# A change to a kernel

A Trainium2 kernel in Tile for eight cores. Each change is traced through the code before it is run; then its result is given, and at the end why.

## The inputs

From the reference program:

~~~python
D_MODEL = 1024
BATCH = 1
SEQ = 1024
DEPTH = 2
GRID_W = 64
CTX_LEN = 256
N_MIXERS = 4
MIX_CONV = 0
MIX_POOL = 1
MIX_MLA = 2
MIX_CHUNK = 3
BRANCH = D_MODEL
EPS = 1e-6
CONV_WIDTH = 31
POOL_WINDOWS = (2, 4, 8, 16)
POOL_GROUP = BRANCH // len(POOL_WINDOWS)
MLA_HEADS = D_MODEL // 128
MLA_NOPE = 128
MLA_ROPE = 64
MLA_V = 128
MLA_Q_RANK = 3 * D_MODEL // 8
MLA_KV_RANK = D_MODEL // 4
MLA_KVC = MLA_KV_RANK + MLA_ROPE
MLA_SCALE = (MLA_NOPE + MLA_ROPE) ** -0.5
ROPE_THETA = 10000.0
Q_BLOCK = 128
CHUNK = 128
CHUNK_GROUPS = 8
CHUNK_GC = BRANCH // CHUNK_GROUPS
kernel_name = 'hybrid_interleaved_diffusion_block'
_drawn_inputs = setup_float32
def setup_float32(seed: int = 0) -> dict:
    key = jax.random.key(0)
    ks = iter(jax.random.split(key, 40))
    def nrm(shape, s):
        return jax.random.normal(next(ks), shape, jnp.float32) * s
    nA, nB, nC, nD = (_n_layers_of(k) for k in range(N_MIXERS))
    D, E = D_MODEL, BRANCH
    HQK = MLA_HEADS * (MLA_NOPE + MLA_ROPE)
    HKV = MLA_HEADS * (MLA_NOPE + MLA_V)
    HV = MLA_HEADS * MLA_V
    return {
        'x': nrm((BATCH, SEQ, D), 1.0),
        'c': nrm((BATCH, D), 1.0),
        'ctx': nrm((BATCH, CTX_LEN, D), 1.0),
        'c_ctx': nrm((D,), 1.0),
        'norm_g': 1.0 + nrm((DEPTH, D), 0.05),
        'w_mod': nrm((DEPTH, D, 3 * D), 0.5 * D ** -0.5),
        'b_mod': nrm((DEPTH, 3 * D), 0.01),
        'cv_w_in': nrm((nA, D, 3 * E), D ** -0.5),
        'cv_dw': nrm((nA, CONV_WIDTH, E), CONV_WIDTH ** -0.5),
        'cv_db': nrm((nA, E), 0.01),
        'cv_ln_g': 1.0 + nrm((nA, E), 0.05),
        'cv_ln_b': nrm((nA, E), 0.01),
        'cv_w_out': nrm((nA, E, D), E ** -0.5),
        'pl_w_in': nrm((nB, D, 2 * E), D ** -0.5),
        'pl_w_grp': nrm((nB, len(POOL_WINDOWS), POOL_GROUP, POOL_GROUP), POOL_GROUP ** -0.5),
        'pl_scale': 1.0 + nrm((nB, E), 0.05),
        'pl_w_out': nrm((nB, E, D), E ** -0.5),
        'ml_w_in': nrm((nC, D, MLA_KVC + MLA_Q_RANK + HV), D ** -0.5),
        'ml_q_norm': 1.0 + nrm((nC, MLA_Q_RANK), 0.05),
        'ml_kv_norm': 1.0 + nrm((nC, MLA_KV_RANK), 0.05),
        'ml_w_uq': nrm((nC, MLA_Q_RANK, HQK), MLA_Q_RANK ** -0.5),
        'ml_w_ukv': nrm((nC, MLA_KV_RANK, HKV), MLA_KV_RANK ** -0.5),
        'ml_nope_norm': 1.0 + nrm((nC, 2, MLA_NOPE), 0.05),
        'ml_rope_norm': 1.0 + nrm((nC, 2, MLA_ROPE), 0.05),
        'ml_w_out': nrm((nC, HV, D), HV ** -0.5),
        'ch_w_in': nrm((nD, D, 3 * E), D ** -0.5),
        'ch_ln_g': 1.0 + nrm((nD, E), 0.05),
        'ch_ln_b': nrm((nD, E), 0.01),
        'ch_w_s': nrm((nD, CHUNK_GROUPS, CHUNK, CHUNK), CHUNK ** -0.5),
        'ch_b_s': 1.0 + nrm((nD, CHUNK, CHUNK_GROUPS), 0.05),
        'ch_w_out': nrm((nD, E, D), E ** -0.5),
    }
def setup_float32(seed=0):
    import zlib
    import numpy as np
    out = dict(_drawn_inputs(seed))
    spreads = {}
    factors = {'norm_g': 3.738,
     'b_mod': 6.801,
     'cv_db': 8.0,
     'cv_ln_g': 8.0,
     'cv_ln_b': 33.185,
     'pl_scale': 6.262}
    for name, (base, spread) in spreads.items():
        noise = np.random.default_rng([zlib.crc32(name.encode()), seed]).standard_normal(out[name].shape)
        drawn = base * np.exp(spread * noise) if base else spread * noise
        out[name] = jnp.asarray(drawn.astype(out[name].dtype))
    for name, factor in factors.items():
        out[name] = (out[name] * factor).astype(out[name].dtype)
    return out
def setup_inputs():
    return {k: jnp.asarray(v).astype(jnp.bfloat16) for k, v in setup_float32(0).items()}
~~~

## The kernel

This version passes the check below.

~~~python
import numpy as np
import ml_dtypes
import concourse.bass as bass
from concourse import mybir
from concourse.libnrt import PhysicalAddress, get_dma_mask_from_physical, logical_to_physical_core_id
BF = mybir.dt.bfloat16
F32 = mybir.dt.float32
ACT = mybir.ActivationFunctionType
ALU = mybir.AluOpType
AX = ("core_a", "core_b", "hbm")
EPS = 1e-6
P = 128
H = 144
def input_shard_spec():
    return {
        "x": (None, AX, None),
        "w_mod": (None, None, AX),
        "b_mod": (None, AX),
        "cv_dw": (None, None, AX),
        "cv_db": (None, AX),
    }
def _consts():
    bf = ml_dtypes.bfloat16
    cm = np.zeros((P, 256), np.float32)
    cm[:, :P] = np.eye(P)
    cm[np.arange(P), P + np.arange(P) % 32] = 1
    L = 1024
    tab = np.zeros((8, P, 544), np.float32)
    for core in range(8):
        t = core * P + np.arange(P)
        for g in range(4):
            h = 1 << g
            tab[core, :, g * P:(g + 1) * P] = 1.0 / (np.minimum(t + h, L) - np.maximum(t - h, 0))
        for w in range(2):
            i = core * P - 8 + 16 * w + np.arange(P)
            tab[core, :, 512 + w] = (i >= 0) & (i < L)
        for i in range(8):
            if core > 0:
                tab[core, (core - 1) * 16 + 8 + i, 514 + i] = 1
            if core < 7:
                tab[core, (core + 1) * 16 + i, 522 + i] = 1
    return cm.astype(bf), tab.reshape(8 * P, 544).astype(bf)
def kernel(tc, ins, outs):
    nc = tc.nc
    out = outs[0]
    cm_np, tab_np = _consts()
    cm_d = nc.inline_tensor(cm_np, name="cmask")
    tab_d = nc.inline_tensor(tab_np, name="ctab")
    G8 = [list(range(8))]
    V, S, T, PL = nc.vector, nc.scalar, nc.tensor, nc.gpsimd
    dma = nc.sync.dma_start
    dma2 = nc.scalar.dma_start
    pools = [tc.tile_pool(name="sb", bufs=1), tc.tile_pool(name="ps", bufs=8, space=bass.MemoryType.PSUM)]
    sb, pp = [p.__enter__() for p in pools]
    def st(shape, dt=BF, name=None, tag=None):
        return sb.tile(shape, dt, name=name, tag=tag or name)
    def ps(dt=F32, name="psb"):
        return pp.tile([P, 512 if dt == F32 else 1024], dt, name=name, tag="ps")
    def after(a, b, sync=False):
        cls = mybir.DependencyClass.Sync if sync else mybir.DependencyClass.NoSync
        tc.add_manual_dep(a.ins, b.ins.name, mybir.DependencyInfo(cls, mybir.DependencyReason.DATA), reason="order")
        return a
    vrc = st([8, P], BF, "vrc")
    vra = st([22, P], BF, "vra")
    cm = st([P, 256], BF, "cm")
    xo = st([P, 1024], BF, "xo")
    wm = [st([P, 8, 384], BF, f"wm{i}") for i in range(2)]
    wmr = [ins["w_mod"][i].rearrange("(k p) n -> p k n", p=P) for i in range(2)]
    dma(out=xo[:], in_=ins["x"][0])
    dma2(out=cm[:], in_=cm_d[:, :])
    dma(out=wm[0][:], in_=wmr[0])
    dma(out=vrc[:], in_=ins["c"][0].rearrange("(k p) -> k p", p=P))
    ident = cm[:, 0:P]
    mask = cm[:, P:P + 32]
    ones = st([P, P], BF, "ones")
    V.memset(ones[:], 1.0)
    onesf = st([P, P], F32, "onesf")
    PL.memset(onesf[:], 1.0)
    nhalf = st([P, 2], F32, "nhalf")
    V.memset(nhalf[:], -0.5)
    warm = st([P, 1], BF, "warm")
    S.activation(warm[:], ones[:, 0:1], ACT.Silu)
    dma(out=vra[0:16, :], in_=ins["norm_g"][:, :].rearrange("a (k p) -> (a k) p", p=P))
    dma(out=vra[16:22, :], in_=ins["b_mod"][:, :].rearrange("a (m p) -> (a m) p", p=P))
    xe = st([16, 1024], BF, "xe")
    pid = nc.sync.partition_id()
    w0 = st([P, 8, 3, P], BF, "w0")
    wi = ins["cv_w_in"][0].rearrange("(k p) n -> p k n", p=P)
    def load_w0(j):
        return dma(out=w0[:, :, j, :], in_=wi[:, :, bass.ds(pid * P + j * 1024, P)])
    load_w0(1)
    dma(out=xe[0:8, :], in_=ins["x"][0, 0:8, :])
    dma(out=xe[8:16, :], in_=ins["x"][0, 120:128, :])
    vrb = st([32, P], BF, "vrb")
    PL.memset(vrb[:], 0.0)
    dwr = st([31, P], BF, "dwr")
    dma(out=dwr[:], in_=ins["cv_dw"][0])
    dma(out=vrb[0:8, :], in_=ins["cv_ln_g"][0].rearrange("(k p) -> k p", p=P))
    dma(out=vrb[8:16, :], in_=ins["cv_ln_b"][0].rearrange("(k p) -> k p", p=P))
    dma(out=vrb[24:25, :], in_=ins["cv_db"][:, :])
    marks = st([P, 16], BF, "marks")
    nmark = [0]
    def mark():
        n = nmark[0]
        nmark[0] += 1
        return after(PL.memset(marks[0:1, n:n + 1], 0.0), cc.last_trigger)
    xg = [st([P, 8, 2, P], BF, f"xg{i}") for i in range(4)]
    modg = [st([P, 8, 3], F32, f"modg{i}") for i in range(2)]
    edg = st([P, 1024], BF, "edg")
    sgr = st([P, 8, H], BF, "sgr")
    yrx = st([P, 8, H + 4], BF, "yrx")
    V.memset(yrx[:], 1.0)
    yr = yrx[:, :, 2:H + 2]
    shared = xg + modg + [edg, sgr, yrx]
    ctx = tc.collective(replica_groups=G8, shared_outs=[t[:] for t in shared], sems=len(shared) + 4)
    cc = ctx.__enter__()
    sem = {id(t): s for t, s in zip(shared, cc.sems)}
    fsem = cc.sems[len(shared):]
    def gather(dst, src, pat):
        inc = cc.remote_dma_broadcast_einops(dst[:], src, remote_sem=sem[id(dst)], repeat=pat)
        cc.wait_inc(sem[id(dst)], inc, acquire=[dst[:]])
        return mark()
    def a2a(dst, src_tile):
        src = src_tile[:]
        src = bass.AP(src.tensor, src.offset, [list(src.ap[0]), [P, 8], [1, H]])
        view = dst[:, :, 2:H + 2] if dst is yrx else dst[:]
        inc = cc.remote_dma_broadcast_einops(view, src, remote_sem=sem[id(dst)],
                                             rearrange="R p S f -> S p R f")
        cc.wait_inc(sem[id(dst)], inc, acquire=[dst[:]])
        return mark()
    def spin(n, src, dep=None, w=512):
        pj = ps(F32, "pj")
        for _ in range(n):
            r = T.matmul(pj[:, 0:w], ident, src, start=True, stop=True)
            if dep is not None:
                after(r, dep)
        return r
    ss2 = st([P, 2], F32, "ss2")
    ssx = st([P, 1], F32, "ssx")
    junk = st([P, 512], BF, "junk")
    junk2 = st([P, 512], BF, "junk2")
    S.activation(junk[:], xo[:, 0:512], ACT.Square, accum_out=ss2[:, 0:1])
    V.scalar_tensor_tensor(junk2[:], xo[:, 512:1024], 1.0, xo[:, 512:1024], ALU.mult, ALU.mult, accum_out=ss2[:, 1:2])
    V.tensor_tensor(ssx[:], ss2[:, 0:1], ss2[:, 1:2], ALU.add)
    rx = st([P, 1], F32, "rx")
    V.tensor_scalar(rx[:], ssx[:], 1.0 / 1024, EPS, ALU.mult, ALU.add)
    PL.tensor_tensor(rx[:], rx[:], nhalf[:, 0:1], ALU.pow)
    xh = st([P, 1024], BF, "xh")
    xs = st([P, 8, P], BF, "xs")
    def send_x(i):
        c = slice(256 * i, 256 * i + 256)
        V.tensor_scalar(xh[:, c], xo[:, c], rx[:], None, ALU.mult)
        tp = ps(BF, "tp")
        for j in range(2):
            T.transpose(tp[:, j * P:(j + 1) * P], xh[:, (2 * i + j) * P:(2 * i + j + 1) * P], ident)
        (S.copy if i == 1 else V.tensor_copy)(xs[:, 2 * i:2 * i + 2, :].rearrange("p k f -> p (k f)"), tp[:, 0:256])
        return gather(xg[i], xs[:, 2 * i:2 * i + 2, :], "R p k f -> S p R k f")
    cp0 = send_x(0)
    tv = ps(BF, "tv")
    T.transpose(tv[:, 0:8], vrc[:, :], ident[0:8, 0:8])
    vecc = st([P, 8], F32, "vecc")
    V.tensor_copy(vecc[:], tv[:, 0:8])
    tva = ps(BF, "tva")
    lasttva = T.transpose(tva[:, 0:22], vra[:, :], ident[0:22, 0:22])
    sc_ = st([P, 8], BF, "silc")
    vec = st([P, 22], F32, "vec")
    V.tensor_copy(vec[:], tva[:, 0:22])
    silc = S.activation(sc_[:], vecc[:], ACT.Silu)
    mods = [st([P, 3], F32, f"mods{i}") for i in range(2)]
    def mod(i, dep=None, vdep=None):
        pm = ps(F32, "pm")
        for m in range(3):
            for k in range(8):
                r = T.matmul(pm[:, m:m + 1], wm[i][:, k, m * P:(m + 1) * P], sc_[:, k:k + 1], start=k == 0, stop=k == 7)
                if m == 0 and k == 7:
                    pm1 = r
                if dep is not None:
                    after(r, dep)
        m = V.tensor_tensor(mods[i][:], pm[:, 0:3], vec[:, 16 + 3 * i:19 + 3 * i], ALU.add)
        if vdep is not None:
            after(m, vdep)
        gather(modg[i], mods[i][:], "R p m -> S p R m")
        return r, pm1
    def mod_vec(i, dep=None):
        A = st([P, 8], F32, f"A{i}")
        mg = modg[i][:].rearrange("p r m -> p (r m)")
        a = V.scalar_tensor_tensor(A[:], mg[:, 8:16], 1.0, vec[:, 8 * i:8 + 8 * i], ALU.add, ALU.mult)
        if dep is not None:
            after(a, dep)
        return A, mg[:, 0:8], mg[:, 16:24]
    pmm, pm1 = mod(0)
    A0, sh0, gt0 = mod_vec(0)
    after(load_w0(0), pmm, True)
    send_x(1)
    send_x(2)
    cp3 = send_x(3)
    gather(edg, xe[:], "R p f -> S (R p) f")
    after(load_w0(2), cp3, True)
    xT = st([P, 8, H], BF, "xT")
    tp = ps(BF, "tp")
    for k in range(8):
        lasttp = T.transpose(tp[:, k * P:(k + 1) * P], xo[:, k * P:(k + 1) * P], ident)
    pdw = ps(F32, "pdw")
    for p in range(4):
        for j in range(4):
            m = T.matmul(pdw[32 * p:32 * p + 32, 8 * j:8 * j + 8], dwr[:, 32 * j:32 * j + 32], ident[0:31, p:32:4],
                         start=True, stop=True, tile_position=(0, 32 * p), skip_group_check=True)
            after(m, lasttp)
    lasttp = spin(1, xo[:, 0:256], m, 256)
    S.copy(xT[:, :, 8:136], tp[:, :].rearrange("p (k f) -> p k f", k=8))
    after(dma(out=wm[1][:], in_=wmr[1]), cp3, True)
    tab = st([P, 544], BF, "tab")
    after(dma(out=tab[:], in_=tab_d[bass.ds(pid * P, P), :]), cp3, True)
    sel = tab[:, 514:530]
    wo0 = st([P, 8, 1024], BF, "wo0")
    wo1 = st([P, 8, 1024], BF, "wo1")
    wpl = st([P, 8, 2048], BF, "wpl")
    wgrp = st([P, 4, 2, 256], BF, "wgrp")
    plr = st([8, P], BF, "plr")
    wo0r = ins["cv_w_out"][0].rearrange("(k p) n -> p k n", p=P)
    wo1r = ins["pl_w_out"][0].rearrange("(k p) n -> p k n", p=P)
    wplr = ins["pl_w_in"][0].rearrange("(k p) n -> p k n", p=P)
    for hh in range(2):
        s4 = slice(4 * hh, 4 * hh + 4)
        after(dma(out=wo0[:, s4, :], in_=wo0r[:, s4, :]), cp3, True)
    after(dma(out=plr[:], in_=ins["pl_scale"][0].rearrange("(k p) -> k p", p=P)), cp3, True)
    after(dma(out=wpl[:, 0:2, 0:1024], in_=wplr[:, 0:2, 0:1024]), cp3, True)
    sh0b = st([P, 8], BF, "sh0b")
    V.tensor_copy(sh0b[:], sh0)
    w0s = st([P, 3, 8, P], BF, "w0s")
    def scale_w0(j, k0=0, k1=8, dep=None):
        for k in range(k0, k1):
            w = V.tensor_scalar(w0s[:, j, k, :], w0[:, k, j, :], A0[:, k:k + 1], None, ALU.mult)
            if j == 2:
                after(w, dep or bacp)
        return w
    bias0 = st([P, 3], F32, "bias0")
    scale_w0(1)
    lasts0 = scale_w0(0)
    onw = st([P, 512], BF, "onw")
    PL.memset(onw[:], 1.0)
    pin = [[ps(F32, "pin") for _ in range(2)] for _ in range(2)]
    def inproj(acc, j, h, i, last=True):
        r = None
        for kk in range(2):
            k = 2 * i + kk
            r = T.matmul(acc[:, :], w0s[:, j, k, :], xg[i][:, 4 * h:4 * h + 4, kk, :], start=k == 0, stop=last and k == 7)
        return r
    def inproj_h(h, i):
        inproj(pin[h][1], 1, h, i)
        r = inproj(pin[h][0], 0, h, i, False)
        if i == 3:
            r = T.matmul(pin[h][0][:, :], dba[:], onw[:], start=False, stop=True)
        return r
    pb0 = ps(F32, "pb0")
    def bias_mm(n, j, dep):
        for k in range(8):
            m = T.matmul(pb0[:, n:n + 1], w0[:, k, j, :], sh0b[:, k:k + 1], start=k == 0, stop=k == 7, skip_group_check=True)
            after(m, dep)
        return m
    for h in range(2):
        r = after(inproj(pin[h][1], 1, h, 0), lasttp)
    tvb = ps(BF, "tvb")
    after(T.transpose(tvb[:, 0:32], vrb[:, :], ident[0:32, 0:32]), r)
    pinb = bias_mm(0, 1, r)
    for h in range(2):
        pin0 = inproj(pin[h][0], 0, h, 0, False)
    pin1 = bias_mm(2, 0, pin0)
    for i in (1, 2):
        for h in range(2):
            inproj_h(h, i)
    V.tensor_scalar(bias0[:, 0:1], pb0[:, 0:1], 0.5, None, ALU.mult)
    V.tensor_copy(bias0[:, 2:3], pb0[:, 2:3])
    dba = st([P, P], BF, "dba")
    bacp = V.tensor_scalar(dba[:], ident, bias0[:, 2:3], None, ALU.mult)
    vecb = st([P, 32], F32, "vecb")
    V.tensor_copy(vecb[:], tvb[:, 0:32])
    lng, lnb, db = vecb[:, 0:8], vecb[:, 8:16], vecb[:, 24:25]
    dwt = st([P, 4, 8], BF, "dwt")
    S.copy(dwt[:].rearrange("p j q -> p (j q)"), pdw[:, 0:32])
    w4 = st([P, 4, 8, 32], BF, "w4")
    for j in range(4):
        after(V.tensor_tensor(w4[:, j], dwt[:, j, :].unsqueeze(2).broadcast_to([P, 8, 32]),
                              mask.unsqueeze(1).broadcast_to([P, 8, 32]), ALU.mult), lasts0)
    scale_w0(2, 0, 4)
    inproj_h(0, 3)
    lastb1 = inproj(pin[1][1], 1, 1, 3)
    YW = 1024 + 32
    y4 = st([P, 4, YW], BF, "y4")
    PL.memset(y4[:, :, 0:16], 0.0)
    PL.memset(y4[:, :, 1024:YW], 0.0)
    th = st([P, 1024], BF, "th")
    ygp = st([P, 4 + 1024 + 8], BF, "ygp")
    PL.memset(ygp[:, 0:4], 0.0)
    PL.memset(ygp[:, 1028:1036], 0.0)
    sgp = st([P, 1024 + 16], BF, "sgp")
    ycp = st([P, 1024 + 16], BF, "ycp")
    for t in (sgp, ycp):
        PL.memset(t[:, 0:8], 0.0)
        PL.memset(t[:, 1032:1040], 0.0)
    def glu(h):
        sl = slice(512 * h, 512 * h + 512)
        a = S.activation(th[:, sl], pin[h][1][:, :], ACT.Tanh, scale=0.5, bias=bias0[:, 0:1])
        d = V.scalar_tensor_tensor(ygp[:, 4 + 512 * h:516 + 512 * h], th[:, sl], 1.0, pin[h][0][:, :], ALU.add, ALU.mult)
        return a, d
    def rep_mm(acc, j, n0, off, n):
        for p in range(4):
            rows = slice(0, P) if n < 512 else slice(32 * j, 32 * j + 32)
            m = T.matmul(acc[32 * p:32 * p + 32, n0:n0 + n], ident[rows, 32 * j:32 * j + 32], ygp[rows, off + p:off + p + n],
                         start=True, stop=True, tile_position=(rows.start, 32 * p), skip_group_check=True)
            after(m, order[0])
        return m
    pgc = {}
    def gmm(h, ks, dep):
        if h not in pgc:
            pgc[h] = ps(F32, "pgc")
        for k in ks:
            m = T.matmul(pgc[h][:, :], w0s[:, 2, k, :], xg[k // 2][:, 4 * h:4 * h + 4, k % 2, :], start=k == 0, stop=k == 7)
            after(m, dep)
        return m
    def gact(h):
        return after(S.activation(sgp[:, 8 + 512 * h:520 + 512 * h], pgc[h][:, :], ACT.Silu, bias=bias0[:, 1:2]), lastcp)
    def evict(h, pys, plan, adep, vdep):
        for j in range(4):
            dst = y4[:, j, 12 + 512 * h:524 + 512 * h]
            if plan[j] == "A":
                adep = after(S.copy(dst, pys[j][:, :]), adep)
            else:
                vdep = after(V.tensor_copy(dst, pys[j][:, :]), vdep)
        return adep, vdep
    order = [gmm(0, range(2), lastb1)]
    _, lastd = glu(0)
    pys = [ps(F32, "py") for _ in range(4)]
    for j in range(4):
        lastrep = rep_mm(pys[j], j, 0, 1, 512)
    for kk in range(2):
        after(T.matmul(pin[1][0][:, :], w0s[:, 0, 6 + kk, :], xg[3][:, 4:8, kk, :], start=False, stop=False), lastrep)
    lastab = after(T.matmul(pin[1][0][:, :], dba[:], onw[:], start=False, stop=True), lastrep)
    bias_mm(1, 2, lastab)
    lasta, d1 = glu(1)
    lastcp, lastd = evict(0, pys, "AAAV", lasta, lastd)
    after(d1, lastd)
    order[0] = gmm(0, range(2, 3), lastab)
    order[0], _ = mod(1, order[0], d1)
    pys = [ps(F32, "py") for _ in range(4)]
    for j in range(4):
        lastrep = rep_mm(pys[j], j, 0, 513, 512)
    lastcp, lastd = evict(1, pys, "VAVA", lastcp, d1)
    order[0] = lastrep
    for c0, cn in ((0, 480), (480, 272), (752, 272)):
        pc = ps(F32, "pc")
        for q in range(8):
            for j in range(4):
                lastc = T.matmul(pc[32 * j:32 * j + 32, 0:cn], w4[:, j, q, :], y4[:, j, c0 + 4 * q:c0 + 4 * q + cn],
                                 start=q == 0, stop=q == 7, tile_position=(0, 32 * j))
                after(lastc, order[0])
        if c0 == 0:
            py = ps(F32, "py")
            order[0] = lastc
            for j in range(4):
                order[0] = rep_mm(py, j, 4 * j, 1025, 4)
            lastd = after(V.tensor_copy(y4[:, :, 1036:1040], py[:, 0:16].rearrange("p (j c) -> p j c", j=4)), lastd)
            lastd = after(V.tensor_copy(bias0[:, 1:2], pb0[:, 1:2]), lastd)
            scale_w0(2, 4, 8, lastd)
        if c0 == 480:
            yev = V.tensor_scalar(ycp[:, 8 + c0:8 + c0 + cn], pc[:, 0:cn], 0.5, db, ALU.mult, ALU.add)
        else:
            S.activation(ycp[:, 8 + c0:8 + c0 + cn], pc[:, 0:cn], ACT.Identity, scale=0.5, bias=db)
    evm = a2a(yrx, ycp)
    gmm(0, range(3, 8), lastc)
    gact(0)
    g1m = gmm(1, range(4), lastc)
    gt1 = modg[1][:].rearrange("p r m -> p (r m)")[:, 16:24]
    dgt = st([P, 8, P], BF, "dgt")
    after(V.tensor_tensor(dgt[:], ident.unsqueeze(1).broadcast_to([P, 8, P]), gt1.unsqueeze(2).broadcast_to([P, 8, P]), ALU.mult), yev)
    gtb = st([P, 1024], BF, "gtb")
    idA, idB = ident, cm[:, 112:128]
    def gram(pq, src, k):
        a, b = src[:, k, 0:P], src[:, k, 16:H]
        T.matmul(pq[:, 0:P], a, a, start=k == 0, stop=k == 7, skip_group_check=True)
        return T.matmul(pq[:, P:H], b, src[:, k, P:H], start=False, stop=k == 7, skip_group_check=True)
    ids = st([P, P], BF, "ids")
    after(V.tensor_scalar(ids[:], ident, 1.0 / 1024, None, ALU.mult), lasts0)
    def diag_of(pq, dst, add):
        V.scalar_tensor_tensor(junk[:, P:H], pq[:, P:H], 1024 * add, ids[:, 112:128], ALU.add, ALU.mult, accum_out=dst[:, 1:2])
        V.scalar_tensor_tensor(junk[:, 0:P], pq[:, 0:P], 1024 * add, ids[:], ALU.add, ALU.mult, accum_out=dst[:, 0:1])
    val = st([P, 2], F32, "val")
    after(V.tensor_copy(val[:], tab[:, 512:514]), yev)
    def spread(col, dt, name, dep=None, vdep=None, adep=None):
        d = st([P, H], dt, name)
        v = V.tensor_scalar(d[:, 0:P], idA, col[:, 0:1], None, ALU.mult)
        if vdep is not None:
            after(v, vdep)
        if adep is None:
            PL.tensor_scalar(d[:, P:H], idB, col[:, 1:2], None, ALU.mult)
        else:
            after(S.activation(d[:, P:H], idB, ACT.Copy, scale=col[:, 1:2]), adep)
        pb = ps(F32, "pb")
        r = T.matmul(pb[:, 0:H], (ones if dt == BF else onesf)[:], d[:], start=True, stop=True)
        if dep is not None:
            after(r, dep)
        return pb[:, 0:H], r
    pgr = ps(F32, "pgr")
    for r in range(8):
        m = T.matmul(pgr[:, 0:P + 1], yrx[:, r, 2:P + 2], yrx[:, r, 1:P + 2], start=r == 0, stop=r == 7, skip_group_check=True)
        after(m, g1m)
        lastgr = T.matmul(pgr[:, P + 1:H + 2], yrx[:, r, 18:H + 2], yrx[:, r, P + 2:H + 3], start=False, stop=r == 7,
                          skip_group_check=True)
    gmm(1, range(4, 8), lastgr)
    g1a = gact(1)
    mu = st([P, 2], F32, "mu")
    m2 = st([P, 2], F32, "m2")
    rs = st([P, 2], F32, "rs")
    V.tensor_scalar(mu[:], pgr[:, 0:H + 2:H + 1], 1.0 / 1024, None, ALU.mult)
    V.scalar_tensor_tensor(m2[:], mu[:], 1.0, mu[:], ALU.mult, ALU.mult)
    diag_of(pgr[:, 1:H + 1], rs, EPS)
    for w in range(2):
        eps = V.tensor_scalar(rs[:, w:w + 1], rs[:, w:w + 1], m2[:, w:w + 1], EPS, ALU.subtract, ALU.max)
    rsp = PL.tensor_tensor(rs[:], rs[:], nhalf[:], ALU.pow)
    evg = a2a(sgr, sgp)
    after(cc.last_trigger, rsp)
    gtcs = []
    pmu, pbm = spread(mu, BF, "dmu", None, eps)
    mub = st([P, H], BF, "mub")
    mubc = V.tensor_copy(mub[:], pmu)
    for h in range(2):
        pgt = ps(F32, "pgt")
        after(T.matmul(pgt[:, :], ones[:], dgt[:, 4 * h:4 * h + 4, :], start=True, stop=True), pbm)
        gtc = S.copy(gtb[:, 512 * h:512 * h + 512], pgt[:, :])
        gtcs.append(gtc)
    spin(2, w0s[:, 0, 0:4, :], pbm)
    u = st([P, 8, H], BF, "u")
    def u_sub(q, E):
        s2 = slice(2 * q, 2 * q + 2)
        return E.tensor_tensor(u[:, s2], yr[:, s2], mub[:].unsqueeze(1).broadcast_to([P, 2, H]), ALU.subtract)
    prs, pbr = spread(rs, BF, "drs", None, mubc, g1a)
    u_sub(0, V)
    u_sub(1, V)
    after(u_sub(2, PL), evg)
    after(u_sub(3, PL), evg)
    for g in gtcs:
        after(g, g1a)
    rsb = st([P, H], BF, "rsb")
    rsc = V.tensor_copy(rsb[:], prs)
    ph = ps(F32, "ph")
    for k in range(8):
        m = T.matmul(ph[:, 16 * k:16 * k + 16], edg[:, k * P:(k + 1) * P], sel, start=True, stop=True)
        after(m, pbr)
    tpl = ps(BF, "tpl")
    after(T.transpose(tpl[:, 0:8], plr[:, :], ident[0:8, 0:8]), m)
    pls = st([P, 8], F32, "pls")
    spin(4, w0s[:, 0, 0:4, :], pbr)
    z = st([P, 8, H], BF, "z")
    po = [ps(F32, "po") for _ in range(3)]
    def reg(banks, d, w):
        return banks[d // 3][:, (d % 3) * w:(d % 3 + 1) * w]
    vchain = [rsc]
    achain = [gtcs[-1]]
    def vc(x):
        vchain[0] = after(x, vchain[0])
        return x
    def ac(x):
        achain[0] = after(x, achain[0])
    def z_mult(q):
        s2 = slice(2 * q, 2 * q + 2)
        if q == 0:
            for k in range(2):
                vc(V.tensor_tensor(u[:, k, :], u[:, k, :], rsb[:], ALU.mult))
        else:
            vc(V.tensor_tensor(u[:, s2], u[:, s2], rsb[:].unsqueeze(1).broadcast_to([P, 2, H]), ALU.mult))
        if q % 2:
            for k in (2 * q, 2 * q + 1):
                vc(V.tensor_scalar(u[:, k, :], u[:, k, :], lng[:, k:k + 1], lnb[:, k:k + 1], ALU.mult, ALU.add))
            ac(S.activation(z[:, s2], u[:, s2], ACT.Silu))
        else:
            for k in (2 * q, 2 * q + 1):
                ac(S.activation(z[:, k, :], u[:, k, :], ACT.Silu, scale=lng[:, k:k + 1], bias=lnb[:, k:k + 1]))
    def z_gate(k0, k1):
        zl = V.tensor_tensor(z[:, k0:k1], z[:, k0:k1], sgr[:, k0:k1], ALU.mult)
        vc(zl)
        kd = [(k, d) for k in range(k0, k1) for d in range(8)]
        if k1 == 8:
            kd = [(k, d) for ds in ((0, 1, 2), (3, 4, 5), (6, 7)) for k in (6, 7) for d in ds]
        for k, d in kd:
            if 1:
                T.matmul(reg(po, d, H), wo0[:, k, d * P:(d + 1) * P], z[:, k, :], start=k == 0 and d % 3 == 0, stop=k == 7,
                         skip_group_check=True)
        return zl
    z_mult(0)
    z_mult(1)
    z_gate(0, 1)
    z_gate(1, 2)
    z_mult(2)
    z_gate(2, 4)
    z_mult(3)
    z_gate(4, 6)
    zl = z_gate(6, 8)
    A1, sh1, _ = mod_vec(1, zl)
    x1a = st([P, 8, H], BF, "x1a")
    x1n = st([P, 8, P + 4], BF, "x1n")
    after(V.tensor_copy(x1n[:, :, P:P + 1], sh1.unsqueeze(2)), zl)
    ph3 = ph[:, 0:P].rearrange("p (k f) -> p k f", k=8)
    after(V.tensor_copy(pls[:], tpl[:, 0:8]), zl)
    after(V.tensor_copy(xT[:, :, 0:8], ph3[:, :, 0:8]), zl)
    after(V.tensor_copy(xT[:, :, 136:144], ph3[:, :, 8:16]), zl)
    for hh, k0, k1, dep in ((0, 2, 4, evm), (0, 4, 5, evm), (0, 5, 8, evg), (1, 0, 4, evg), (1, 4, 8, evg)):
        after(dma(out=wpl[:, k0:k1, 1024 * hh:1024 * hh + 1024], in_=wplr[:, k0:k1, 1024 * hh:1024 * hh + 1024]), dep, True)
    after(dma(out=wgrp[:], in_=ins["pl_w_grp"][0].rearrange("g (c p) n -> p g c n", p=P)), evg, True)
    after(dma(out=wo1[:, 4:8, :], in_=wo1r[:, 4:8, :]), evg, True)
    for hh in range(2):
        c5 = slice(512 * hh, 512 * hh + 512)
        after(dma(out=wo1[:, 0:4, c5], in_=wo1r[:, 0:4, c5]), evg, True)
    x1t = st([P, 8, H], BF, "x1t")
    GW = P + 1
    pv = {g: ps(F32, "pv") for g in (1, 3, 2, 0)}
    pr = ps(F32, "pr")
    def v_mm(g, ks):
        for k in ks:
            for n in range(2):
                c = 2 * g + n
                m = T.matmul(pv[g][:, n * H:(n + 1) * H], wpl[:, k, c * P:(c + 1) * P], x1a[:, k, :],
                             start=k == 0 and n == 0, stop=k == 7, skip_group_check=True)
        return m
    for d in range(8):
        V.scalar_tensor_tensor(x1t[:, d, :], reg(po, d, H), gt0[:, d:d + 1], xT[:, d, :], ALU.mult, ALU.add)
        S.activation(x1a[:, d, :], x1t[:, d, :], ACT.Copy, scale=A1[:, d:d + 1])
        gram(pr, x1t, d)
        if d >= 5:
            for g in (1, 3, 2, 0):
                v_mm(g, (d - 5,))
    for g in (1, 3, 2, 0):
        v_mm(g, (3,))
    x1r = st([P, 1024], BF, "x1r")
    r1 = st([P, 2], F32, "r1")
    diag_of(pr, r1, EPS)
    V.tensor_scalar(r1[:, 1:2], r1[:, 1:2], EPS, None, ALU.max)
    PL.tensor_tensor(r1[:], r1[:], nhalf[:], ALU.pow)
    dr1 = st([P, H], BF, "dr1")
    V.tensor_scalar(dr1[:, 0:P], idA, r1[:, 0:1], val[:, 0:1], ALU.mult, ALU.mult)
    V.tensor_scalar(dr1[:, P:H], idB, r1[:, 1:2], val[:, 1:2], ALU.mult, ALU.mult)
    v_mm(1, range(4, 8))
    lastv = v_mm(3, range(4, 8))
    pb1 = ps(F32, "pb1")
    after(T.matmul(pb1[:, 0:H], ones[:], dr1[:], start=True, stop=True), lastv)
    r1b = st([P, H], BF, "r1b")
    V.tensor_copy(r1b[:], pb1[:, 0:H])
    for g in (2, 0):
        v_mm(g, range(4, 8))
    bias1 = st([P, 8], F32, "bias1")
    sg1 = st([P, 8, P], BF, "sg1")
    vt = st([P, 8, H], BF, "vt")
    vr = st([P, 8, H], BF, "vr")
    s_a = st([P, 8, H], BF, "s_a")
    s_b = st([P, 8, H], BF, "s_b")
    pd = st([P, 8, P], BF, "pd")
    def v_evict(g):
        t2 = slice(2 * g, 2 * g + 2)
        S.copy(vr[:, t2], pv[g][:, 0:2 * H].rearrange("p (n f) -> p n f", n=2))
        V.tensor_tensor(vt[:, t2], vr[:, t2],
                        r1b[:].unsqueeze(1).broadcast_to([P, 2, H]), ALU.mult)
    def pooled(g):
        t2 = slice(2 * g, 2 * g + 2)
        E = PL if g == 1 else V
        cur, lo, hi, sh = vt, 0, H, 1
        nxt = s_a
        for lev in range(g + 1):
            a = 1 if lev == 0 else sh // 2
            b = 0 if lev == 0 else sh // 2
            lo2, hi2 = lo + a, hi - b
            E.tensor_tensor(nxt[:, t2, lo2:hi2], cur[:, t2, lo2 - a:hi2 - a], cur[:, t2, lo2 + b:hi2 + b], ALU.add)
            cur, nxt = nxt, (s_b if nxt is s_a else s_a)
            lo, hi, sh = lo2, hi2, sh * 2
        E.tensor_tensor(nxt[:, t2, 8:136], cur[:, t2, 8:136],
                        tab[:, g * P:(g + 1) * P].unsqueeze(1).broadcast_to([P, 2, P]), ALU.mult)
        E.tensor_tensor(pd[:, t2], nxt[:, t2, 8:136], vt[:, t2, 8:136], ALU.subtract)
    for hh in range(4):
        s2 = slice(2 * hh, 2 * hh + 2)
        V.tensor_tensor(x1n[:, s2, 0:P], x1a[:, s2, 8:136], r1b[:, 8:136].unsqueeze(1).broadcast_to([P, 2, P]), ALU.mult)
    v_evict(1)
    pooled(1)
    def gate_mm(pq, g, n, dep=None):
        c = 2 * g + n
        for k in range(8):
            r = T.matmul(pq[:, n * GW:(n + 1) * GW], wpl[:, k, 1024 + c * P:1024 + (c + 1) * P], x1n[:, k, 0:GW],
                         start=k == 0, stop=k == 7, skip_group_check=True)
            if dep is not None:
                after(r, dep)
        return r
    def gate_act(pq, g, n0=0, n1=2):
        pq3 = pq[:, 0:2 * GW].rearrange("p (n f) -> p n f", n=2)
        S.copy(bias1[:, 2 * g + n0:2 * g + n1].unsqueeze(2), pq3[:, n0:n1, P:P + 1])
        for n in range(n0, n1):
            c = 2 * g + n
            S.activation(sg1[:, c, :], pq3[:, n, 0:P], ACT.Silu, bias=bias1[:, c:c + 1])
    for g in (3, 2, 1):
        pq = ps(F32, "pq")
        for n in range(2):
            lastq = gate_mm(pq, g, n)
        gate_act(pq, g)
    pq = ps(F32, "pq")
    lastq = gate_mm(pq, 0, 0, lastq)
    pqx = ps(F32, "pq")
    gate_act(pq, 0, 0, 1)
    v_evict(3)
    pooled(3)
    v_evict(2)
    v_evict(0)
    pooled(2)
    pooled(0)
    y1 = st([P, 8, P], BF, "y1")
    def grp(g, dep):
        pw = ps(F32, "pw")
        for n in range(2):
            for c in range(2):
                r = T.matmul(pw[:, n * P:(n + 1) * P], wgrp[:, g, c, n * P:(n + 1) * P], pd[:, 2 * g + c, :],
                             start=c == 0, stop=c == 1, skip_group_check=True)
                after(r, dep)
        for n in range(2):
            c = 2 * g + n
            V.scalar_tensor_tensor(y1[:, c, :], pw[:, P * n:P * n + P], pls[:, c:c + 1], sg1[:, c, :], ALU.mult, ALU.mult)
        return r
    lastq = grp(2, grp(3, lastq))
    lastq = gate_mm(pqx, 0, 1, lastq)
    gate_act(pqx, 0, 1, 2)
    lastq = grp(0, grp(1, lastq))
    fs = st([P, 1024], BF, "fs")
    og = st([P, 1024], BF, "og")
    groups = ((0, 1), (2, 3), (4, 5), (6, 7))
    pf = [ps(F32, "pf") for _ in range(4)]
    KA, KB = (6, 7, 4, 5), (2, 3, 0, 1)
    prev = [lastq]
    def out_mm(q, ks):
        c = slice(256 * q, 256 * q + 256)
        ptr = ps(BF, "ptr")
        for d in (2 * q, 2 * q + 1):
            prev[0] = after(T.transpose(ptr[:, (d % 2) * P:(d % 2 + 1) * P], x1t[:, d, 8:136], ident), prev[0])
        S.copy(x1r[:, c], ptr[:, 0:256])
        for k in ks:
            r = T.matmul(pf[q][:, 0:256], y1[:, k, :], wo1[:, k, c], start=k == 6, stop=k == 1)
            if prev[0] is not None:
                after(r, prev[0])
            prev[0] = r
        if 1 in ks:
            o = V.tensor_tensor(og[:, c], pf[q][:, 0:256], gtb[:, c], ALU.mult)
            if lastf:
                after(o, lastf[-1])
            lastf.append(V.tensor_tensor(fs[:, c], og[:, c], x1r[:, c], ALU.add))
    lastf = []
    out_mm(0, KA + KB)
    out_mm(1, KA + KB)
    out_mm(2, KA + KB)
    out_mm(3, KA + KB)
    orow = out[0].rearrange("(r p) n -> p r n", p=P)
    def slot(q, r0, r1):
        ds = groups[q]
        return xg[min(q, 3)][:, r0:r1, ds[0] % 2:ds[0] % 2 + len(ds)].rearrange("p r k f -> p r (k f)")
    for arm in tc.SwitchCoreId([mybir.EngineType.Pool, mybir.EngineType.SP]):
        me = arm.logical % 8
        base = arm.logical - me
        def phys(r):
            return logical_to_physical_core_id(base + r, arm.node_id_4, trn_type="TRN2")
        masks = [get_dma_mask_from_physical(phys(r), phys(0)) for r in range(8)]
        pa = PhysicalAddress.from_phys(phys(0), node_id=arm.node_id_4)
        for q, ds in enumerate(groups):
            c = slice(P * ds[0], P * (ds[-1] + 1))
            if me:
                cc.remote_dma(slot(q, me, me + 1)[:, 0], fs[:, c], remote_sem=fsem[q],
                              pid=pa.pnc, routing_id=pa.rid, dma_engine_mask=masks[me])
            else:
                cc.wait_inc(fsem[q], sum(bin(m).count("1") for m in masks[1:]), acquire=[slot(q, 0, 8)])
        if not me:
            def own(c):
                dma(out=out[0, 0:P, c], in_=fs[:, c])
            def others(q):
                ds = groups[q]
                dma(out=orow[:, 1:8, P * ds[0]:P * (ds[-1] + 1)], in_=slot(q, 1, 8))
            own(slice(0, 512))
            others(0)
            others(1)
            own(slice(512, 1024))
            others(2)
            others(3)
    ctx.__exit__(None, None, None)
    for p in reversed(pools):
        p.__exit__(None, None, None)
~~~

## The check

Each version is built for the chip and then run in the instruction-level simulator with its race detector on. The run must end, and the outputs must be finite and agree with the reference within bounds. A version can fail by a data race, a semaphore race, a deadlock, NaN or inf, wrong values, a read of memory that it has not written, or a refusal by the build. The simulator fills memory that was never written with NaN and refuses most reads of bytes that still belong to an earlier tile. Tile gives a tile its slot at its first write; tiles of one tag take their slots in the order in which the code first writes them, while other ready work may be reordered; a deadlock over slots is found when the kernel is built. The race detector takes semaphore waits and drains, with what follows from them, as order. Queue order serves between TensorE's matmuls and transposes, except in the row-tile case below; on another engine it does not order a compute instruction's write after an earlier compute instruction's read, whatever the distance. It also counts as data races, when nothing orders them, two engines on one PSUM bank and 32-partition quadrant, reads included; two matmuls from different row tiles of one tiling mode into one bank and quadrant; and two Pool instructions in which different Q7 cores both read or both write the same 16 partitions, the cores being counted from each operand's start partition. A wait on an engine's compute instruction covers its earlier compute instructions. Most reads of SBUF or PSUM bytes last written under another tensor's name are refused, padding included.

## Change 1, to the kernel above

~~~diff
--- before.py
+++ after.py
@@ -216,14 +216,13 @@
     wo1 = st([P, 8, 1024], BF, "wo1")
     wpl = st([P, 8, 2048], BF, "wpl")
     wgrp = st([P, 4, 2, 256], BF, "wgrp")
-    plr = st([8, P], BF, "plr")
+    plsb = st([P, 1024], BF, "plsb")
     wo0r = ins["cv_w_out"][0].rearrange("(k p) n -> p k n", p=P)
     wo1r = ins["pl_w_out"][0].rearrange("(k p) n -> p k n", p=P)
     wplr = ins["pl_w_in"][0].rearrange("(k p) n -> p k n", p=P)
     for hh in range(2):
         s4 = slice(4 * hh, 4 * hh + 4)
         after(dma(out=wo0[:, s4, :], in_=wo0r[:, s4, :]), cp3, True)
-    after(dma(out=plr[:], in_=ins["pl_scale"][0].rearrange("(k p) -> k p", p=P)), cp3, True)
     after(dma(out=wpl[:, 0:2, 0:1024], in_=wplr[:, 0:2, 0:1024]), cp3, True)
     sh0b = st([P, 8], BF, "sh0b")
     V.tensor_copy(sh0b[:], sh0)
@@ -386,6 +385,7 @@
         V.scalar_tensor_tensor(junk[:, 0:P], pq[:, 0:P], 1024 * add, ids[:], ALU.add, ALU.mult, accum_out=dst[:, 0:1])
     val = st([P, 2], F32, "val")
     after(V.tensor_copy(val[:], tab[:, 512:514]), yev)
+    drsb = []
     def spread(col, dt, name, dep=None, vdep=None, adep=None):
         d = st([P, H], dt, name)
         v = V.tensor_scalar(d[:, 0:P], idA, col[:, 0:1], None, ALU.mult)
@@ -394,7 +394,7 @@
         if adep is None:
             PL.tensor_scalar(d[:, P:H], idB, col[:, 1:2], None, ALU.mult)
         else:
-            after(S.activation(d[:, P:H], idB, ACT.Copy, scale=col[:, 1:2]), adep)
+            drsb.append(after(S.activation(d[:, P:H], idB, ACT.Copy, scale=col[:, 1:2]), adep))
         pb = ps(F32, "pb")
         r = T.matmul(pb[:, 0:H], (ones if dt == BF else onesf)[:], d[:], start=True, stop=True)
         if dep is not None:
@@ -439,16 +439,13 @@
     after(u_sub(2, PL), evg)
     after(u_sub(3, PL), evg)
     for g in gtcs:
-        after(g, g1a)
+        after(g, drsb[0])
     rsb = st([P, H], BF, "rsb")
     rsc = V.tensor_copy(rsb[:], prs)
     ph = ps(F32, "ph")
     for k in range(8):
         m = T.matmul(ph[:, 16 * k:16 * k + 16], edg[:, k * P:(k + 1) * P], sel, start=True, stop=True)
         after(m, pbr)
-    tpl = ps(BF, "tpl")
-    after(T.transpose(tpl[:, 0:8], plr[:, :], ident[0:8, 0:8]), m)
-    pls = st([P, 8], F32, "pls")
     spin(4, w0s[:, 0, 0:4, :], pbr)
     z = st([P, 8, H], BF, "z")
     po = [ps(F32, "po") for _ in range(3)]
@@ -500,16 +497,19 @@
     x1n = st([P, 8, P + 4], BF, "x1n")
     after(V.tensor_copy(x1n[:, :, P:P + 1], sh1.unsqueeze(2)), zl)
     ph3 = ph[:, 0:P].rearrange("p (k f) -> p k f", k=8)
-    after(V.tensor_copy(pls[:], tpl[:, 0:8]), zl)
     after(V.tensor_copy(xT[:, :, 0:8], ph3[:, :, 0:8]), zl)
-    after(V.tensor_copy(xT[:, :, 136:144], ph3[:, :, 8:16]), zl)
-    for hh, k0, k1, dep in ((0, 2, 4, evm), (0, 4, 5, evm), (0, 5, 8, evg), (1, 0, 4, evg), (1, 4, 8, evg)):
+    xtc = after(V.tensor_copy(xT[:, :, 136:144], ph3[:, :, 8:16]), zl)
+    after(dma(out=wgrp[:], in_=ins["pl_w_grp"][0].rearrange("g (c p) n -> p g c n", p=P)), evm, True)
+    after(dma(out=plsb[:], in_=ins["pl_scale"][:, :].broadcast_to([P, 1024])), evm, True)
+    for hh, k0, k1, dep in ((0, 2, 4, evg), (0, 4, 8, evg), (1, 0, 4, evg), (1, 4, 8, evg)):
         after(dma(out=wpl[:, k0:k1, 1024 * hh:1024 * hh + 1024], in_=wplr[:, k0:k1, 1024 * hh:1024 * hh + 1024]), dep, True)
-    after(dma(out=wgrp[:], in_=ins["pl_w_grp"][0].rearrange("g (c p) n -> p g c n", p=P)), evg, True)
     after(dma(out=wo1[:, 4:8, :], in_=wo1r[:, 4:8, :]), evg, True)
     for hh in range(2):
         c5 = slice(512 * hh, 512 * hh + 512)
         after(dma(out=wo1[:, 0:4, c5], in_=wo1r[:, 0:4, c5]), evg, True)
+    for g in range(4):
+        after(V.tensor_tensor(wgrp[:, g], wgrp[:, g], plsb[:, 256 * g:256 * g + 256].unsqueeze(1).broadcast_to([P, 2, 256]),
+                              ALU.mult), xtc)
     x1t = st([P, 8, H], BF, "x1t")
     GW = P + 1
     pv = {g: ps(F32, "pv") for g in (1, 3, 2, 0)}
@@ -615,9 +615,9 @@
                 r = T.matmul(pw[:, n * P:(n + 1) * P], wgrp[:, g, c, n * P:(n + 1) * P], pd[:, 2 * g + c, :],
                              start=c == 0, stop=c == 1, skip_group_check=True)
                 after(r, dep)
-        for n in range(2):
-            c = 2 * g + n
-            V.scalar_tensor_tensor(y1[:, c, :], pw[:, P * n:P * n + P], pls[:, c:c + 1], sg1[:, c, :], ALU.mult, ALU.mult)
+        for a, b in ((0, 1), (1, 2)) if g == 0 else ((0, 2),):
+            t2 = slice(2 * g + a, 2 * g + b)
+            V.tensor_tensor(y1[:, t2], pw[:, P * a:P * b].rearrange("p (n f) -> p n f", n=b - a), sg1[:, t2], ALU.mult)
         return r
     lastq = grp(2, grp(3, lastq))
     lastq = gate_mm(pqx, 0, 1, lastq)
~~~

### Trace

1. The hunks, in order.
- `plr` [8,128] becomes `plsb` [128,1024] BF (2048 B per partition), and the `plr` DMA behind `cp3` goes.
- A list `drsb` is added, and `spread` appends its ScalarE `d[:, P:H]` write to it.
- The two `gtb` copies are ordered after `drsb[0]` instead of `g1a`.
- The `tpl` PSUM tile (tag `ps`), its transpose and the tile `pls` go.
- The copy into `pls` goes, and the second halo copy is named `xtc`.
- The `wgrp` load moves behind `evm`, a broadcast load of `plsb` is added, and the `wpl` loads are re-split behind `evg`.
- Four VectorE multiplies scale `wgrp` in place.
- `grp` replaces its `scalar_tensor_tensor` by a `tensor_tensor` over one or two blocks.

2. Names. Does anything still read `plr`, `pls` or `tpl`? `plr` was read only by the removed transpose, `tpl` only by the removed copy, and `pls` only by the replaced line in `grp`. None is left. The `m` that fed the transpose has no other reader before it is reassigned.

3. Space. The big tiles in bytes per partition are: `wm` 12288, `w0` 6144, `xg` 16384, `wo0` 16384, `wo1` 16384, `wpl` 32768, `wgrp` 4096, `w0s` 6144, `y4` 8448. These make 119040. The 2 KiB class (`xo`, `xe`, `edg`, `sgr`, `yrx`, `xh`, `xs`, `xT`, `w4`, `th`, `ygp`, `sgp`, `ycp`, `dgt`, `gtb`, `u`, `z`, `x1a`, `x1n`, `x1t`, `x1r`, four pooling buffers, `sg1`, `pd`, `y1`, `fs`, `og`) comes to about 65000. `tab`, `junk`, `junk2`, `onw` and the small tiles add roughly 10000. With `plsb` the total is near 196000, against about 208 KiB (212992). The margin is well above 5 KiB.

4. The `plsb` load. `ins["pl_scale"][:, :]` is [1,1024], since the two layers are one conv and one pool, and it is not in the shard spec. `.broadcast_to([P, 1024])` gives row step 0 and count 128 on the source. The Trainium skill's DMA page forbids repeated elements in a destination and says a source may repeat. The destination names 128 × 1024 distinct elements. Each run is 2048 B and there are 128 of them, far below the descriptor limit. Every byte of `plsb` is written before use.

5. `wpl` coverage. For columns 0:1024, rows k 0:2 come from the early load, 2:4 and 4:8 from the new tuple. For columns 1024:2048, 0:4 and 4:8 are loaded. All 8 × 2048 entries are written once. `v_mm(g, (0,))` at `d == 5` and `gate_mm` later find them by tracked dependencies.

6. Do the moved loads form a cycle? `evm` is the Pool memset after the trigger of the `ycp` exchange. That trigger depends on `ycp`, on convolution matmuls and on `y4`, none of which reads `wgrp` or `plsb`. `evg` follows the later `sgp` exchange. SP meets `evm` waits first and `evg` waits after, the order in which Pool issues them.

7. The scaling multiplies. `wgrp[:, g]` is [128,2,256]. `plsb[:, 256g:256g+256]` after `unsqueeze(1)` and broadcast is [128,2,256]. g=0 takes 0:256, g=1 takes 256:512, g=3 takes 768:1024. All operands are SBUF BF16 starting at partition 0, so the two-input quadrant condition is not met. Input and output patterns are identical, each element being written where it was read. `tensor_tensor` has no 2-port mode, so the halves hazard of an overlapping copy does not arise.

8. Who orders wgrp DMA, multiply and matmul? The DMA writes `wgrp`, VectorE reads and rewrites it, and `grp` reads it on TensorE. The code order is DMA, multiply, matmul, so Tile records both read-after-write edges with semaphores. The `after(..., xtc)` edge only adds queue order on VectorE. `xtc` waits for `zl` and `ph`, and neither needs `wgrp`.

9. Is the arithmetic the same? Formerly the output channel c·128+p, c = 2g+n, was multiplied by `pls[p, c]`, which is `pl_scale[128c+p]`. Now weight column j of group g, for every input row and both input halves, is multiplied by `pl_scale[256g+j]`. With j = 128n+p the index is 256g+128n+p, the same number. The scale is independent of the contraction index, so it commutes with the sum. One extra BF16 rounding of the weights is added, of the size of the rounding already on `y1`.

10. `grp` evacuation. For g=3, 2, 1 the pair is (0,2): `pw[:, 0:256]` viewed as [128,2,128], `sg1[:, 2g:2g+2]`, output `y1[:, 2g:2g+2]`. For g=0 the pairs are (0,1) and (1,2), giving `y1[:, 0:1]` with `pw[:, 0:128]`, and `y1[:, 1:2]` with `pw[:, 128:256]`. Only one input is in PSUM, which the PSUM page allows, and the output is in SBUF. The matmuls for both n are issued before any read of the bank, and Tile serialises the two engines on it. `sg1[:, 1]` comes from `gate_act(pqx, 0, 1, 2)`, traced before `grp(0, ...)`. All eight `y1` blocks are written.

11. The `gtc` edge. Is `drsb[0]` defined? The `mu` call has `adep` None and goes to Pool. The `rs` call passes `g1a`, so the one append happens before the loop. The edge points from an earlier traced copy to a later activation; `after(d1, lastd)` has the same direction and is built, but the question of a cycle remains. The activation needs `rs`, the `g1a` order and `drs` storage. `rs` comes from `pgr` and Pool's power. None of these needs `pgt` evacuated.

12. Slots for that edge. Held before the copies are at most `pgt` twice, the spin `pj`, `pmu`'s bank until `mubc`, and `pgr` until `diag_of`. The activation writes SBUF and claims no bank. The `prs` matmul, even if it waited for a `pgt` bank, is downstream of it: activation, copies, bank, `prs`. The chain has no loop. `achain` starts at `gtcs[-1]`, which is now after the activation and still before the SiLU work. `z_mult`'s activations wait on `rsb`, from `prs`, in the same direction.

13. The removed `tpl` slot. The first-write order becomes `ph`, `pj`, three `po`, then `pr` at d=0 and four `pv` at d=5. After `ph` is freed by the halo copies the live set is 3+1+4 = 8 banks. One fewer tile competes before that. `pb1` needs a freed bank, and `po` is released by the last `x1t` op, as `pb1` needs anyway through `dr1`.

14. Remote writes into `xg` on core 0. Another core's `fs` needs `sgr`, which needs core 0's `sgp`, hence `gact(1)` and all `gmm` reads of `xg`. None of these edges is touched. No semaphore count or wait in the collective is changed.

15. Weighing. No fault follows from the lines. The riskiest new access is the in-place rewrite of `wgrp` between its DMA and the `grp` matmuls; the tracked read-after-write edges of step 8 close it. The next is the forward edge to `drsb[0]`, closed by step 12. The remaining doubts are the builder's view of the broadcast load and the small extra rounding. The forecast is a pass.

Verdict before the run: it passes the check (chance of passing: 88 in 100).

### Result

The version passed the check.

## Why change 1 passed

A near version read memory that it had not written, or went out of bounds:

~~~text
concourse.bass_interp.WorkerFailure: Worker process crashed during simulation: 1 (exit code 1), 2 (exit code 1), 6 (exit code 1), 7 (exit code 1), 8 (exit code 1)
Worker 1 raised RuntimeError: Attempt to read data for sbuf tensor wgrp_276 (id: 48) accessed memory that's uninitialized
(The other workers' errors are in this exception's `raised`, and on stderr.)
~~~

From that version to this one:

~~~diff
--- before.py
+++ after.py
@@ -500,7 +500,4 @@
     after(V.tensor_copy(xT[:, :, 0:8], ph3[:, :, 0:8]), zl)
     xtc = after(V.tensor_copy(xT[:, :, 136:144], ph3[:, :, 8:16]), zl)
-    for g in range(4):
-        after(V.tensor_tensor(wgrp[:, g], wgrp[:, g], plsb[:, 256 * g:256 * g + 256].unsqueeze(1).broadcast_to([P, 2, 256]),
-                              ALU.mult), xtc)
     after(dma(out=wgrp[:], in_=ins["pl_w_grp"][0].rearrange("g (c p) n -> p g c n", p=P)), evm, True)
     after(dma(out=plsb[:], in_=ins["pl_scale"][:, :].broadcast_to([P, 1024])), evm, True)
@@ -511,4 +508,7 @@
         c5 = slice(512 * hh, 512 * hh + 512)
         after(dma(out=wo1[:, 0:4, c5], in_=wo1r[:, 0:4, c5]), evg, True)
+    for g in range(4):
+        after(V.tensor_tensor(wgrp[:, g], wgrp[:, g], plsb[:, 256 * g:256 * g + 256].unsqueeze(1).broadcast_to([P, 2, 256]),
+                              ALU.mult), xtc)
     x1t = st([P, 8, H], BF, "x1t")
     GW = P + 1
~~~

The place most easily broken is the in-place scaling of `wgrp`. The tile has one writer before its first use, `dma(out=wgrp[:], ...)`, and `plsb` likewise has only `dma(out=plsb[:], ...)`. The multiply `V.tensor_tensor(wgrp[:, g], wgrp[:, g], plsb[...])` reads both. Tile derives dependencies from the order in which the code issues accesses, so a read waits only for writes traced before it. Here both DMAs come first, then the four multiplies, then the matmuls in `grp`, which gives read-after-write edges all along. The edge to `xtc` only places the multiplies in VectorE's queue; it says nothing about the loads.

In the near version the same loop stood above the two `dma` lines, still `after(..., xtc)`. The multiplies then had no writer to wait for, and the later loads had to follow them. The message fits: "Attempt to read data for sbuf tensor wgrp_276 ... uninitialized". The reader is likely the g = 0 multiply; the message does not name the instruction. `plsb` was equally unwritten there, though the message names only `wgrp`.

The deciding rule comes from the code order together with Tile's tracking; the message confirms the uninitialised read. Values hold because the scale depends only on the output column, `pl_scale[256g+j]`. A chip run is not run.

The trace in hindsight. The forecast was right. Step 8 decided it: "The code order is DMA, multiply, matmul", exactly the order the near version broke.

Step 12 is false where it says "Held before the copies are at most `pgt` twice, the spin `pj`, `pmu`'s bank until `mubc`, and `pgr`". That is 5 banks; `pgc[1]` is also held until `g1a`, making 6 of 8. The conclusion stands, since `g1a` needs none of those banks freed.

The result settles three doubts: the builder accepts the broadcast load of `plsb`, the forward edge to `drsb[0]` makes no cycle, and the added BF16 rounding of the weights stays within the bounds.

To carry over. When a scaling step is moved onto a weight tile in place, check that the multiply is traced after the DMAs of both the tile and the scale, and before the matmuls; a manual edge to some other instruction does not supply the missing write.
